# A change to a kernel

A Trainium2 kernel in Tile. Each change is traced through the code before it is run; then its result is given, and at the end why.

## The inputs

From the reference program:

~~~python
D_MODEL = 1024
BATCH = 1
SEQ = 512
DEPTH = 1
CHUNK = 64
Q_BLOCK = 128
N_HEADS_A = 4
HEAD_DIM_A = 128
D_QK_A = 2 * N_HEADS_A * HEAD_DIM_A
D_V_A = 2 * N_HEADS_A * HEAD_DIM_A
D_CONV = D_MODEL
CONV_WIDTH = 3
N_BUCKETS = 32
MAX_DISTANCE = 128
N_GROUPS = 4
EXPERTS_PER_GROUP = 8
N_EXPERTS = N_GROUPS * EXPERTS_PER_GROUP
TOP_K = 2
D_EXPERT = 512
MOE_BLOCK = 512
LN_EPS = 1e-5
RMS_EPS = 1e-6
DEEPNORM_ALPHA = (2.0 * DEPTH) ** 0.25
DEEPNORM_BETA = (8.0 * DEPTH) ** -0.25
N_IN = 2 * D_QK_A + D_V_A + 3 * D_CONV + 2 * D_MODEL
SPLITS = (D_QK_A, 2 * D_QK_A, 2 * D_QK_A + D_V_A,
          2 * D_QK_A + D_V_A + D_CONV, 2 * D_QK_A + D_V_A + 2 * D_CONV,
          2 * D_QK_A + D_V_A + 3 * D_CONV, 2 * D_QK_A + D_V_A + 3 * D_CONV + D_MODEL)
kernel_name = 'hybrid_diffattn_shortconv_hiermoe_deepnorm'
~~~

The reference program's inputs, by name, type and shape:

~~~text
x: float32 [1, 512, 1024]
ln_in_g: float32 [1024]
ln_in_b: float32 [1024]
w_in: float32 [1, 1024, 8192]
b_gate: float32 [1, 2, 1024]
lambda_q: float32 [1, 2, 128]
lambda_k: float32 [1, 2, 128]
subln_g: float32 [1, 256]
rel_bias: float32 [32, 4]
conv_w: float32 [1, 3, 1, 1024]
w_a_proj: float32 [1, 1024, 1024]
w_b_proj: float32 [1, 1024, 1024]
w_o: float32 [1, 1024, 1024]
ln1_g: float32 [1, 1024]
ln1_b: float32 [1, 1024]
w_group: float32 [1, 1024, 4]
b_group: float32 [1, 4]
w_sub: float32 [1, 4, 1024, 8]
b_sub: float32 [1, 4, 8]
w_gate_e: float32 [1, 32, 1024, 512]
w_up_e: float32 [1, 32, 1024, 512]
w_down_e: float32 [1, 32, 512, 1024]
ln2_g: float32 [1, 1024]
ln2_b: float32 [1, 1024]
~~~

## The kernel

This version passes the check below. Parts that the changes do not touch are left out, as marked.

~~~python
from contextlib import ExitStack
import numpy as np
import concourse.bass as bass
import concourse.tile as tile
from concourse import mybir
from concourse._compat import with_exitstack
from concourse.masks import make_identity
F32 = mybir.dt.float32
F32R = mybir.dt.float32r
BF = mybir.dt.bfloat16
I32 = mybir.dt.int32
AF = mybir.ActivationFunctionType
OP = mybir.AluOpType
AX = mybir.AxisListType
PE, ACT, DVE = mybir.EngineType.PE, mybir.EngineType.Activation, mybir.EngineType.DVE
PSUM = bass.MemoryType.PSUM
DRAM = bass.MemoryType.DRAM
S, D = 512, 1024
NT = S // 128
KC = D // 128
H = 4
NE, DE = 32, 512
ALPHA = 2.0 ** 0.25
LAM_INIT = 0.8 - 0.6
SCALE = 128.0 ** -0.5
NEG = -1e30
NPAGE = 22
NDIFF = 640
EARLY = 2
NP = NE // 2
AHEAD = 14
@with_exitstack
def block(ctx: ExitStack, tc, a, out, dump=None, stop=None):
    nc = tc.nc
    ctx.enter_context(tc.manual_schedule())
    pages = ctx.enter_context(tc.tile_pool(name="pages", bufs=NPAGE))
    small = ctx.enter_context(tc.tile_pool(name="small", bufs=1))
    dram = ctx.enter_context(tc.tile_pool(name="dram", bufs=1, space=DRAM))
    mix = ExitStack()
    work = mix.enter_context(tc.tile_pool(name="work", bufs=2))
    def page(name, shape=(128, 2048), dt=F32):
        return pages.tile(list(shape), dt, name=name, tag="pg")
    class Late:
        def __init__(self, name, dt):
            self.name, self.dt, self.pages = name, dt, {}
        def at(self, k):
            i = k // 4
            if i not in self.pages:
                self.pages[i] = page(f"{self.name}{i}", (128, 4, S), self.dt)
            return self.pages[i][:, k % 4, :]
    def rows_of(w):
        return w.rearrange("(k p) c -> p k c", p=128)
    def rsqrt_steps(dst, src, eps, scale, name):
        v = work.tile([128, 1], F32, name=name + "_v")
        i = work.tile([128, 1], I32, name=name + "_i")
        t = work.tile([128, 1], F32, name=name + "_t")
        y = i.bitcast(F32)
        nc.vector.tensor_scalar(v, src, scale, eps, op0=OP.mult, op1=OP.add)
# ... lines 59 to 71 left out
        yield
    def together(*gens, until=None):
        gens = list(gens)
        while gens and (until is None or until in gens):
            gens = [g for g in gens if next(g, "end") != "end"]
        return gens
    HALF = (slice(0, 512), slice(512, 1024))
    def norm_stats(t):
        st = work.tile([128, 4, 6], F32, name="ln_st")
        for i in range(2):
            nc.vector.bn_stats(st[:, i], t[:, HALF[i]])
        return st[:, 0:2]
    def norm_steps(st):
        mv = work.tile([128, 2], F32, name="ln_mv")
        rs = work.tile([128, 1], F32, name="ln_rs")
        nc.vector.bn_aggr(mv, st)
        yield mv, rs
        yield from rsqrt_steps(rs, mv[:, 1:2], 1e-5, 1.0, "ln")
    def normalize(t, mv, rs, g, b):
        for h in HALF:
            nc.vector.scalar_tensor_tensor(t[:, h], t[:, h], mv[:, 0:1], g[:, h], op0=OP.subtract, op1=OP.mult)
            nc.vector.scalar_tensor_tensor(t[:, h], t[:, h], rs, b[:, h], op0=OP.mult, op1=OP.add)
    def layer_norm(t, g, b, st, lead, *others):
        steps = norm_steps(st)
        mv, rs = next(steps)
        for _ in range(lead):
            next(steps)
        rest = together(steps, *others, until=steps)
        normalize(t, mv, rs, g, b)
        together(*rest)
    U = [page(f"u{i}", (128, 2, D)) for i in range(2)]
# ... lines 103 to 105 left out
    early = mix.enter_context(tc.tile_pool(name="early", bufs=1))
    relb = early.tile([32, H], F32, name="relb")
# ... lines 108 to 118 left out
    ident = small.tile([128, 128], F32, name="ident")
    make_identity(nc, ident)
    ones = small.tile([128, 128], F32, name="ones")
    nc.gpsimd.memset(ones, 1.0)
    class Unit:
        def __init__(self, src, name):
            self.src, self.name = src, name
        def load(self):
            self.raw = page("raw_" + self.name, (128, KC, 256))
            nc.sync.dma_start(self.raw, self.src)
        def split(self, eng=nc.vector, first=nc.vector):
            self.hi = page("hi_" + self.name, (128, KC, 256), F32R)
            self.lo = page("lo_" + self.name, (128, KC, 256), F32R)
            for k, eng in ((slice(0, 4), first), (slice(4, 8), eng)):
                nc.scalar.copy(self.hi[:, k], self.raw[:, k])
                eng.tensor_sub(self.lo[:, k], self.raw[:, k], self.hi[:, k].bitcast(F32))
    def win_unit(col):
        return Unit(w_in[:, :, col:col + 256], f"in{col}")
    units = [win_unit(2048 + 256 * j) for j in range(4)]
# ... lines 138 to 141 left out
    wa, wb, wo = rows_of(a["w_a_proj"][0]), rows_of(a["w_b_proj"][0]), rows_of(a["w_o"][0])
# ... lines 143 to 152 left out
    NU = len(units)
    state = {"load": 0, "split": 0}
    def prep(load_to, split_to, *engs):
        while state["load"] < min(load_to, NU):
            units[state["load"]].load()
            state["load"] += 1
        while state["split"] < min(split_to, NU):
            units[state["split"]].split(*engs)
            state["split"] += 1
    class Experts:
        def __init__(self):
            self.free, self.next, self.tiles = 0, 0, {}
            two = "(h g s) (p k) f -> s h p g k f"
            self.g, self.u = (a[n][0].rearrange(two, h=2, g=2, k=KC) for n in ("w_gate_e", "w_up_e"))
            self.d = a["w_down_e"][0].rearrange("(h g s) (j p) c -> s h p j g c", h=2, g=2, p=128)
            self.order = [(i, kind, n) for i in range(NP)
                          for kind, n in [(c, n) for n in range(4) for c in "gu"] + [("d", n) for n in range(4)]]
        def load(self, more=0):
            self.free += more
            while self.free and self.next < len(self.order):
                i, kind, n = self.order[self.next]
                src = getattr(self, kind)[i // 2, i % 2]
                if kind == "d":
                    t = page(f"w{kind}{i}_{n}", (128, 2, D))
                    nc.sync.dma_start(t, src[:, n])
                else:
                    t = page(f"w{kind}{i}_{n}", (128, 2, 2, DE))
                    nc.sync.dma_start(t, src[:, :, 2 * n:2 * n + 2])
                self.tiles[i, kind, n] = t
                self.next += 1
                self.free -= 1
        view = staticmethod(lambda ap: ap.rearrange("p (s g) -> p g s", g=4))
    experts = Experts()
    att = mix.enter_context(tc.tile_pool(name="att", bufs=2))
    ps_mm = mix.enter_context(tc.tile_pool(name="ps_mm", bufs=3, space=PSUM))
    ps_lg = mix.enter_context(tc.tile_pool(name="ps_lg", bufs=2, space=PSUM))
    ps_tp = mix.enter_context(tc.tile_pool(name="ps_tp", bufs=2, space=PSUM))
    ps_pv = mix.enter_context(tc.tile_pool(name="ps_pv", bufs=1, space=PSUM))
# ... lines 191 to 194 left out
    UTH = [page(f"uth{i}", (128, 4, S), F32R) for i in range(2)]
    UTL = [page(f"utl{i}", (128, 4, S), F32R) for i in range(2)]
    uth = lambda k: UTH[k // 4][:, k % 4, :]
    utl = lambda k: UTL[k // 4][:, k % 4, :]
    def transpose_split(src, dst_h, dst_l, tt):
        for i in range(2):
            ps = ps_tp.tile([128, 512], F32, name="tp")
            for k in range(4):
                nc.tensor.transpose(ps[:, k * 128:(k + 1) * 128],
                                    src[:, (i * 4 + k) * 128:(i * 4 + k + 1) * 128], ident)
            psv = ps.rearrange("p (k t) -> p k t", k=4)
            o = dst_h[i][:, :, tt * 128:(tt + 1) * 128]
            nc.scalar.copy(o, psv)
            nc.vector.tensor_sub(dst_l[i][:, :, tt * 128:(tt + 1) * 128], psv, o.bitcast(F32))
    V = [page(f"v{i}", (128, 2, D)) for i in range(2)]
    def tok_group(unit, lh, ll, tt, dst):
        ps = ps_mm.tile([128, 512], F32, name="mm")
        o = ps[:, 0:256]
        sl = slice(tt * 128, (tt + 1) * 128)
        for k in range(KC):
            nc.tensor.matmul(o, lh(k)[:, sl], unit.hi[:, k], start=(k == 0), stop=False)
            nc.tensor.matmul(o, ll(k)[:, sl], unit.hi[:, k], start=False, stop=False)
            nc.tensor.matmul(o, lh(k)[:, sl], unit.lo[:, k], start=False, stop=(k == KC - 1))
        dst(o)
    def v_group(j, tt):
        tok_group(units[j], uth, utl, tt,
                  lambda o: nc.vector.tensor_copy(V[tt // 2][:, tt % 2, j * 256:(j + 1) * 256], o))
    def normalize_apart(t, mv, rs, g, b):
        nb = work.tile([128, 1], F32, name="ln_nb")
        nc.vector.scalar_tensor_tensor(nb, mv[:, 0:1], -1.0, rs, op0=OP.mult, op1=OP.mult)
        for h in HALF:
            nc.scalar.activation(t[:, h], t[:, h], AF.Identity, scale=rs, bias=nb)
            nc.gpsimd.tensor_mul(t[:, h], t[:, h], g[:, h])
        yield
        for h in HALF:
            nc.vector.tensor_add(t[:, h], t[:, h], b[:, h])
    moments = {}
    def input_steps(tt):
        steps = norm_steps(norm_stats(u(tt)))
        moments[tt] = next(steps)
        yield
        yield from steps
    def apart(tt):
        return normalize_apart(u(tt), *moments[tt], g_in, b_in)
    biases = [page(f"bias{i}", (128, 2, 1024)) for i in range(2)]
    def bias_tile(h):
        for c in (slice(0, 512), slice(512, 640)):
            ps = ps_lg.tile([128, 512], F32, name="lg")
            o = ps[:, 0:c.stop - c.start]
            nc.tensor.matmul(o, relb_b[:, h], onehot[:, c])
            nc.scalar.copy(biases[h // 2][:, h % 2, c], o)
    def skew_bias(h):
        scr = dram.tile([128, NDIFF + 1], F32, name=f"scr{h}")
        nc.sync.dma_start(scr[:, 0:NDIFF], biases[h // 2][:, h % 2, 0:NDIFF])
        skew = scr.rearrange("p c -> (p c)")[127:127 + 128 * NDIFF].rearrange("(p c) -> p c", c=NDIFF)
        nc.sync.dma_start(BT[:, h], skew[:, 0:512])
        nc.gpsimd.memset(BT[0:64, h, 448:512], NEG)
# ... lines 252 to 291 left out
    wr = early.tile([128, KC, 36], F32, name="wr")
    rbias = early.tile([128, 36], F32, name="rbias")
    rrow = early.tile([1, 36], F32, name="rrow")
# ... lines 295 to 302 left out
    lam2 = early.tile([1, 4], F32, name="lam2")
# ... lines 304 to 309 left out
    pcol = early.tile([128, 42], F32, name="pcol")
    ps = ps_tp.tile([128, 512], F32, name="tp")
# ... lines 312 to 314 left out
    nlam = early.tile([128, 1], F32, name="nlam")
    ps = ps_tp.tile([128, 512], F32, name="tp")
    nc.tensor.matmul(ps[:, 0:1], ones[0:1, :], lam2[:, 3:4])
    nc.vector.tensor_copy(nlam, ps[:, 0:1])
    ps = ps_tp.tile([128, 512], F32, name="tp")
    nc.tensor.matmul(ps[:, 0:36], ones[0:1, :], rrow)
    nc.vector.tensor_copy(rbias, ps[:, 0:36])
    PV = ps_pv.tile([128, 2, 256], F32, name="pv")
    qk = {}
    NEXT = object()
    OTH, OTL = Late("oth", F32R), Late("otl", F32R)
    oth, otl = OTH.at, OTL.at
    def attention(h, qb):
        t = qk[h]
        W = (qb + 1) * 128
        P = att.tile([128, 2, 512], F32, name="p", bufs=3)
        lg = [ps_lg.tile([128, 512], F32, name="lg") for _ in range(2)]
        sm = work.tile([128, 8], F32, name="sm", bufs=6)
# ... lines 333 to 350 left out
        ps = ps_tp.tile([128, 512], F32, name="tp")
        for kt in range(qb + 1):
            nc.tensor.transpose(ps[:, kt * 128:(kt + 1) * 128], P[:, 0, kt * 128:(kt + 1) * 128], ident)
        pt = att.tile([128, 512], F32, name="pt")
# ... lines 355 to 361 left out
        o = att.tile([128, 2, 256], F32, name="o")
# ... lines 363 to 367 left out
        ps = ps_tp.tile([128, 512], F32, name="tp")
        sl = slice(qb * 128, (qb + 1) * 128)
# ... lines 370 to 382 left out
        def __init__(self):
            self.todo, self.run = [], []
        def step(self):
            if self.todo:
                self.run.append(attention(*self.todo.pop(0)))
            going, self.run = self.run, []
            while going:
                for g in list(going):
                    s = next(g, "end")
                    if s is not None:
                        going.remove(g)
                        if s is NEXT:
                            self.run.append(g)
    behind = Behind()
    def col_group(unit, c, xh, xl, dst):
        ps = ps_mm.tile([128, 512], F32, name="mm")
        sl = slice(c * 128, (c + 1) * 128)
        for k in range(KC):
            nc.tensor.matmul(ps, unit.hi[:, k, sl], xh(k), start=(k == 0), stop=False)
            nc.tensor.matmul(ps, unit.hi[:, k, sl], xl(k), start=False, stop=False)
            nc.tensor.matmul(ps, unit.lo[:, k, sl], xh(k), start=False, stop=(k == KC - 1))
        dst(ps)
    prep(6, 3)
    BT = page("bias_t", (128, H, 512))
    for tt in range(NT):
# ... lines 408 to 412 left out
    for tt in range(NT):
# ... lines 414 to 419 left out
        for kind in range(2):
# ... lines 421 to 433 left out
    M = Late("m", F32)
# ... lines 435 to 456 left out
    iota1 = small.tile([128, 128], F32, name="iota1")
    nc.gpsimd.iota(iota1, pattern=[[1, 128]], base=1, channel_multiplier=0,
                   allow_small_or_imprecise_dtypes=True)
    desc = small.tile([128, NE], F32, name="desc")
    nc.gpsimd.iota(desc, pattern=[[-1, NE]], base=NE, channel_multiplier=0,
                   allow_small_or_imprecise_dtypes=True)
    tri = early.tile([128, 128], BF, name="tri")
    onesb = early.tile([128, 128], BF, name="onesb")
# ... lines 465 to 467 left out
    row1 = small.tile([128, 1], F32, name="row1")
    nc.gpsimd.iota(row1, pattern=[[0, 1]], base=1, channel_multiplier=1,
                   allow_small_or_imprecise_dtypes=True)
    pairs = small.tile([NP, NP], BF, name="pairs")
    nc.gpsimd.tensor_copy(pairs, ident[0:NP, 0:NP])
    expert_no = small.tile([128, NE], F32, name="expert_no")
    nc.gpsimd.iota(expert_no, pattern=[[1, 8], [8, 4]], base=0, channel_multiplier=0,
                   allow_small_or_imprecise_dtypes=True)
    XH, XL = [], []
    part = lambda t, tt: t[tt // 2][:, tt % 2, :]
    RK = small.tile([128, NT, NE], F32, name="rk")
    G = small.tile([128, NT, NE], F32, name="g")
    GP = small.tile([128, NT, NP], F32, name="gp")
    POS = small.tile([128, NT, NP], F32, name="pos")
    POST = small.tile([NP, S], BF, name="post")
    MEM = early.tile([128, NT, NE], BF, name="mem")
    CNT = small.tile([128, NE], F32, name="cnt")
    CAP = small.tile([128, NE], F32, name="cap")
    SEL = small.tile([1, NP], I32, name="sel")
    czh, czl = Late("czh", F32R).at, Late("czl", F32R).at
    for j in range(4):
        T = page(f"conv{j}", (128, 4, S))
        def after_cc(c, o):
            nc.scalar.copy(T[:, c], o)
        def after_ch(c, o):
            k = 2 * j + c
            z, y = T[:, c], T[:, 2 + c]
            tap = lambda i: pcol[:, 16 + 8 * i + k:17 + 8 * i + k]
            nc.vector.tensor_mul(z, o, z)
            nc.scalar.activation(y, z, AF.Identity, scale=tap(2))
            nc.vector.scalar_tensor_tensor(y[:, 1:], z[:, :S - 1], tap(1), y[:, 1:],
                                           op0=OP.mult, op1=OP.add)
            nc.vector.scalar_tensor_tensor(y[:, 2:], z[:, :S - 2], tap(0), y[:, 2:],
                                           op0=OP.mult, op1=OP.add)
        def after_cb(c, o):
            k = 2 * j + c
            y = T[:, 2 + c]
            nc.vector.tensor_mul(y, o, y)
            nc.scalar.copy(czh(k), y)
            nc.vector.tensor_sub(czl(k), y, czh(k).bitcast(F32))
# ... lines 508 to 514 left out
    SB = Late("sb", F32)
# ... lines 516 to 531 left out
            def after_yb(o):
                nc.vector.tensor_mul(sb(k), o, sb(k))
                (nc.vector if k == KC - 1 else nc.gpsimd).tensor_add(m(k), m(k), sb(k))
                nc.scalar.copy(mth(k), m(k))
                nc.vector.tensor_sub(mtl(k), m(k), mth(k).bitcast(F32))
# ... lines 537 to 544 left out
    def o_group(j, tt):
        dst = u(tt)[:, j * 256:(j + 1) * 256]
        if j == 0:
            stats[tt] = work.tile([128, 4, 6], F32, name="ln_st")
        def to(o):
            nc.vector.scalar_tensor_tensor(dst, dst, ALPHA, o, op0=OP.mult, op1=OP.add)
            nc.vector.bn_stats(stats[tt][:, j], dst)
        tok_group(units[ui + j], mth, mtl, tt, to)
    rows, gates = {}, {}
    def turn_x(tt):
# ... lines 555 to 558 left out
        xt = att.tile([128, KC, 128], F32, name="xt", tag="p", bufs=3)
        for i in range(2):
            ps = ps_tp.tile([128, 512], F32, name="tp")
# ... lines 562 to 566 left out
    def parts_x(tt):
        x2 = u(tt)
        xk = x2.rearrange("t (p k) -> t k p", k=KC)
        h, l = (part(t, tt).rearrange("t (k p) -> t k p", k=KC) for t in (XH, XL))
        nc.scalar.copy(h, xk)
        nc.gpsimd.tensor_sub(l, xk, h.bitcast(F32))
        nc.gpsimd.tensor_scalar(x2, x2, ALPHA, None, op0=OP.mult)
    def logits(tt):
        xt = rows[tt]
        ps = ps_pv.tile([128, 256], F32, name="pv")
        for k in range(KC):
            nc.tensor.matmul(ps[:, 0:36], xt[:, k, :], wr[:, k, :], start=(k == 0), stop=(k == KC - 1))
        rows[tt] = ps[:, 0:36]
    grouped = lambda ap: ap.rearrange("p (g s) -> p g s", g=4)
    def gate_steps(tt):
        L = work.tile([128, 36], F32, name="L", bufs=1)
        nc.vector.tensor_add(L, rows.pop(tt), rbias)
        yield
        w = work.tile([128, 16], F32, name="rw")
        col = lambda i: w[:, i:i + 1]
        t4 = work.tile([128, 4], F32, name="t4", bufs=1)
        no = work.tile([128, 4], F32, name="no", bufs=1)
        ms = work.tile([128, NE], F32, name="ms", bufs=1)
        ky = work.tile([128, NE], F32, name="ky", bufs=1)
        oh = [work.tile([128, NE], F32, name=f"oh{i}") for i in range(2)]
# ... lines 592 to 598 left out
        nc.vector.reduce_max(col(3), no, axis=AX.X)
# ... lines 600 to 618 left out
    def rank(tt):
        mem = MEM[:, tt, :]
        rk = ps_tp.tile([128, 512], F32, name="tp")
        for i in range(tt):
            nc.tensor.matmul(rk[:, 0:NE], onesb, MEM[:, i, :], start=(i == 0), stop=False)
        nc.tensor.matmul(rk[:, 0:NE], tri, mem, start=(tt == 0), stop=True)
        nc.vector.scalar_tensor_tensor(experts.view(RK[:, tt, :]), grouped(rk[:, 0:NE]), 1.0, grouped(mem),
                                       op0=OP.add, op1=OP.mult)
    of_pair = lambda ap: ap.rearrange("p t (i j) -> p t i j", j=2)
    def positions():
        A, B = of_pair(RK)[:, :, :, 0], of_pair(RK)[:, :, :, 1]
        ta, tb, tc_, td = (work.tile([128, NT, NP], F32, name=f"pos{i}", bufs=1) for i in range(4))
# ... lines 631 to 642 left out
    def counts():
        ct = ps_tp.tile([128, 512], F32, name="tp")
        for i in range(NT):
            nc.tensor.matmul(ct[:, 0:NE], onesb, MEM[:, i, :], start=(i == 0), stop=(i == NT - 1))
        nc.vector.tensor_copy(experts.view(CNT), grouped(ct[:, 0:NE]))
        nc.gpsimd.memset(CAP[:, 0::2], 64.0)
        nc.vector.tensor_scalar(CAP[:, 1::2], CNT[:, 0::2], 32.5, 32.0, op0=OP.is_lt, op1=OP.mult)
        nc.vector.tensor_scalar(CAP[:, 1::2], CAP[:, 1::2], 64.0, None, op0=OP.add)
        nc.vector.tensor_scalar(SEL, CNT[0:1, 0::2], 32.5, None, op0=OP.is_lt)
    def ratio(tt):
        w, _ = gates[tt]
        nc.scalar.activation(w[:, 9:10], w[:, 8:9], AF.Exp)
    def weight_steps(tt):
        w, oh = gates.pop(tt)
        col = lambda i: w[:, i:i + 1]
        g = experts.view(G[:, tt, :])
        nc.vector.scalar_tensor_tensor(col(10), col(9), 1.0, col(2), op0=OP.add, op1=OP.mult)
# ... lines 660 to 666 left out
        yield
    def slots(dst, j, tt):
        nc.vector.tensor_tensor(dst, iota1.unsqueeze(1).to_broadcast([128, 2, 128]),
                                POS[:, tt, 2 * j:2 * j + 2].unsqueeze(2).to_broadcast([128, 2, 128]),
                                op=OP.is_equal)
# ... lines 672 to 674 left out
    for tt in range(NT):
# ... lines 676 to 717 left out
    work = ctx.enter_context(tc.tile_pool(name="late", bufs=2))
    mw = ctx.enter_context(tc.tile_pool(name="mw", bufs=2))
    ps_y = ctx.enter_context(tc.tile_pool(name="ps_y", bufs=1, space=PSUM))
    ps_x = ctx.enter_context(tc.tile_pool(name="ps_x", bufs=4, space=PSUM))
    ps_gu = ctx.enter_context(tc.tile_pool(name="ps_gu", bufs=1, space=PSUM))
    GU = [ps_gu.tile([128, DE], F32, name=f"gu{i}") for i in range(2)]
    Y = [ps_y.tile([128, 512], F32, name=f"y{i}") for i in range(2)]
    bank = lambda: ps_x.tile([128, 512], F32, name="x")
    disp, weight = {}, {}
    def dispatch(j):
        S_ = mw.tile([128, NT, 2, 128], F32R, name="S", bufs=1)
        for tt in range(NT):
            slots(S_[:, tt], j, tt)
        XG = page(f"xg{j}", (128, KC, 256))
        disp[j] = XG
        yield
        for k in range(KC):
            if k % 2 == 0:
                ps = bank()
            o = ps[:, (k % 2) * 256:(k % 2) * 256 + 256]
            sl = slice(k * 128, (k + 1) * 128)
            for tt in range(NT):
                nc.tensor.matmul(o, part(XH, tt)[:, sl], S_[:, tt], start=(tt == 0), stop=False)
                nc.tensor.matmul(o, part(XL, tt)[:, sl], S_[:, tt], start=False, stop=(tt == NT - 1))
            if k % 2:
                nc.scalar.copy(XG[:, k - 1:k + 1], ps.rearrange("p (k s) -> p k s", k=2))
                yield
        ps = bank()
        for i in range(2):
            for tt in range(NT):
                nc.tensor.matmul(ps[:, 2 * i:2 * i + 2], S_[:, tt, i].bitcast(F32), GP[:, tt, 2 * j:2 * j + 2],
                                 start=(tt == 0), stop=(tt == NT - 1))
        w = mw.tile([128, 4], F32, name="w")
        nc.scalar.copy(w, ps[:, 0:4])
        for i in range(2):
            weight[2 * j + i] = w[:, 3 * i:3 * i + 1]
        yield
    def select(i):
        return nc.values_load(SEL[0:1, i:i + 1], engines=(PE,), min_val=0, max_val=1,
                              skip_runtime_bounds_check_because="a comparison's result")
    def of_rows(t, sel, p):
        t = t[:, bass.ds(sel, 1)] if p == 0 else t[:, p // 2:p // 2 + 1]
        return t.rearrange("p o c -> p (o c)")
    def up(i, sel):
        base = i % 2 * 128
        for k in range(KC):
            for t, kind in zip(GU, "gu"):
                w = experts.tiles[i, kind, k // 2][:, :, k % 2]
                for p in range(4):
                    nc.tensor.matmul(t[32 * p:32 * p + 32], disp[i // 2][:, k, base + 32 * p:base + 32 * p + 32],
                                     of_rows(w, sel, p), start=(k == 0), stop=(k == KC - 1))
            if k % 2:
                experts.load(2)
            yield
    def act(gate, up_, w):
        h = mw.tile([128, DE], F32, name="h", bufs=1)
        nc.scalar.activation(h, gate, AF.Silu)
        nc.vector.scalar_tensor_tensor(h, h, w, up_, op0=OP.mult, op1=OP.mult)
        return h
    def turn(h):
        ps = bank()
        for f in range(4):
            nc.tensor.transpose(ps[:, f * 128:(f + 1) * 128], h[:, f * 128:(f + 1) * 128], ident)
        ht = mw.tile([128, 4, 128], F32, name="ht")
        nc.scalar.copy(ht, ps.rearrange("p (f s) -> p f s", f=4))
        return ht
    def down(i, sel, ht):
        for f in range(4):
            for hf in range(2):
                w = experts.tiles[i, "d", f][:, :, HALF[hf]]
                for p in range(4):
                    nc.tensor.matmul(Y[hf][32 * p:32 * p + 32], ht[:, f, 32 * p:32 * p + 32],
                                     of_rows(w, sel, p), start=(f == 0), stop=(f == 3))
        experts.load(4)
    def parts_y(ys):
        YS = mw.tile([128, 2, D], F32R, name="ys", bufs=1)
        for c, y in zip(HALF, ys):
            nc.scalar.copy(YS[:, 0, c], y)
        for c, y in zip(HALF, ys):
            nc.vector.tensor_sub(YS[:, 1, c], y, YS[:, 0, c].bitcast(F32))
        return YS
    def rows_of(i):
        ps = bank()
        nc.tensor.matmul(ps, pairs[:, i:i + 1].to_broadcast([NP, 128]), POST)
        st = mw.tile([128, S], F32R, name="st", bufs=1)
        nc.vector.tensor_scalar(st, ps, row1, None, op0=OP.is_equal)
        return st
    def combine(st, YS):
        for tt in range(NT):
            for c in HALF:
                ps = bank()
                for n in range(2):
                    nc.tensor.matmul(ps, st[:, tt * 128:(tt + 1) * 128], YS[:, n, c], start=(n == 0), stop=(n == 1))
                o = u(tt)[:, c]
                nc.vector.tensor_add(o, o, ps)
                yield
    def advance(gen, n=99):
        for _ in range(n):
            if gen is None or next(gen, "end") == "end":
                return
    NCH = small.tile([128, NE], F32, name="nch")
    START = small.tile([128, NE], F32, name="start")
    NPASS = small.tile([1, 1], I32, name="npass")
    OVER = small.tile([128, NT, NE], F32, name="over")
    PASS = small.tile([128, 1], F32, name="pass")
    def count_over():
        t, o = (mw.tile([128, NE], F32, name=f"over{i}", bufs=1) for i in range(2))
        nc.gpsimd.tensor_sub(o, CNT, CAP)
        nc.gpsimd.tensor_scalar(NCH, o, 0.5, None, op0=OP.is_gt)
        for n in (128.5, 256.5, 384.5):
            nc.gpsimd.tensor_scalar(t, o, n, None, op0=OP.is_gt)
            nc.gpsimd.tensor_add(NCH, NCH, t)
        nc.gpsimd.tensor_copy(o, NCH)
        for n in (1, 2, 4, 8, 16):
            nc.gpsimd.tensor_copy(t, o)
            nc.gpsimd.tensor_add(o[:, n:], t[:, n:], t[:, :NE - n])
        nc.gpsimd.tensor_sub(START, o, NCH)
        nc.gpsimd.tensor_copy(NPASS, o[0:1, NE - 1:NE])
        nc.gpsimd.tensor_sub(OVER, RK, CAP.unsqueeze(1).to_broadcast([128, NT, NE]))
        nc.gpsimd.memset(PASS, 0.0)
    def one_pass():
        sm = mw.tile([128, 6, NE], F32, name="sm", bufs=1)
        t4 = mw.tile([128, 3, NT], F32, name="t4", bufs=1)
        no = mw.tile([1, 1], I32, name="no", bufs=1)
        big = mw.tile([128, NT, NE], F32, name="big", bufs=1)
        chunk, ind, tmp = sm[:, 0], sm[:, 1], sm[:, 2]
        col = lambda i: sm[:, 3, i:i + 1]
        nc.vector.tensor_scalar(chunk, START, PASS, -1.0, op0=OP.subtract, op1=OP.mult)
        nc.vector.tensor_tensor(tmp, chunk, NCH, op=OP.is_lt)
        nc.vector.scalar_tensor_tensor(ind, chunk, -0.5, tmp, op0=OP.is_gt, op1=OP.mult)
        nc.vector.tensor_scalar(PASS, PASS, 1.0, None, op0=OP.add)
        nc.vector.tensor_mul(tmp, ind, expert_no)
        nc.vector.reduce_sum(col(0), tmp, axis=AX.X)
        nc.vector.tensor_copy(no, col(0)[0:1])
        ev = nc.values_load(no[0:1, 0:1], min_val=0, max_val=NE - 1)
        pages_ = {}
        for n in range(2):
            for c, w in (("g", "w_gate_e"), ("u", "w_up_e")):
                t = page(f"over{c}{n}", (128, 4, DE))
                nc.sync.dma_start(t, a[w][0].rearrange("e (p k) f -> e p k f", k=KC)[bass.ds(ev, 1), :, 4 * n:4 * n + 4])
                pages_[c, n] = t
        for n in range(2):
            t = page(f"overd{n}", (128, 2, D))
            nc.sync.dma_start(t, a["w_down_e"][0].rearrange("e (j p) c -> e p j c", p=128)[bass.ds(ev, 1), :, 2 * n:2 * n + 2])
            pages_["d", n] = t
        nc.vector.tensor_mul(tmp, ind, chunk)
        nc.vector.reduce_sum(col(1), tmp, axis=AX.X)
        nc.vector.tensor_scalar(col(1), col(1), 128.0, None, op0=OP.mult)
        each = ind.unsqueeze(1).to_broadcast([128, NT, NE])
        nc.vector.tensor_tensor(big, OVER, each, op=OP.mult)
        nc.vector.reduce_sum(t4[:, 0], big, axis=AX.X)
        nc.vector.tensor_scalar(t4[:, 0], t4[:, 0], col(1), None, op0=OP.subtract)
        nc.vector.tensor_tensor(big, experts_g, each, op=OP.mult)
        nc.vector.reduce_sum(t4[:, 1], big, axis=AX.X)
        so = mw.tile([128, NT, 128], F32R, name="so", tag="S", bufs=1)
        for tt in range(NT):
            nc.vector.tensor_scalar(so[:, tt], iota1, t4[:, 0, tt:tt + 1], None, op0=OP.is_equal)
        xt = page("over_x", (128, KC, 128))
        for n in range(2):
            ps = bank()
            for k in range(4):
                o = ps[:, k * 128:(k + 1) * 128]
                sl = slice((4 * n + k) * 128, (4 * n + k + 1) * 128)
                for tt in range(NT):
                    nc.tensor.matmul(o, part(XH, tt)[:, sl], so[:, tt], start=(tt == 0), stop=False)
                    nc.tensor.matmul(o, part(XL, tt)[:, sl], so[:, tt], start=False, stop=(tt == NT - 1))
            nc.scalar.copy(xt[:, 4 * n:4 * n + 4], ps.rearrange("p (k s) -> p k s", k=4))
        ps = bank()
        for tt in range(NT):
            nc.tensor.matmul(ps[:, 0:2], so[:, tt].bitcast(F32), t4[:, 1, tt:tt + 1].to_broadcast([128, 2]),
                             start=(tt == 0), stop=(tt == NT - 1))
        w = mw.tile([128, 4], F32, name="w")
        nc.scalar.copy(w[:, 0:2], ps[:, 0:2])
        ps = bank()
        for tt in range(NT):
            nc.tensor.transpose(ps[:, tt * 128:(tt + 1) * 128], so[:, tt].bitcast(F32), ident)
        st = mw.tile([128, S], F32R, name="st2", bufs=1)
        nc.scalar.copy(st, ps)
        gu = [bank() for _ in range(2)]
        for k in range(KC):
            for t, c in zip(gu, "gu"):
                nc.tensor.matmul(t, xt[:, k], pages_[c, k // 4][:, k % 4], start=(k == 0), stop=(k == KC - 1))
        ht = turn(act(*gu, w[:, 0:1]))
        ys = [bank() for _ in range(2)]
        for f in range(4):
            for t, c in zip(ys, HALF):
                nc.tensor.matmul(t, ht[:, f], pages_["d", f // 2][:, f % 2, c], start=(f == 0), stop=(f == 3))
        advance(combine(st, parts_y(ys)))
    experts_g = G
    POS_T = bank()
    for tt in range(NT):
        nc.tensor.transpose(POS_T[0:NP, tt * 128:(tt + 1) * 128], POS[:, tt], ident)
    nc.scalar.copy(POST, POS_T[0:NP])
    coming = dispatch(0)
    advance(coming, 2)
    sels = {0: select(0)}
    steps = up(0, sels[0])
    for _ in range(3):
# ... lines 916 to 919 left out
    for i in range(NP):
# ... lines 921 to 925 left out
        advance(steps)
        h = act(*GU, weight[i])
        if i == 0:
            count_over()
        else:
            st = rows_of(i - 1)
            adding = combine(st, YS)
        if i == NP - 1:
            gb_2 = page("gb_2", (128, 2, D))
            nc.sync.dma_start(gb_2[:, 0], a["ln2_g"].to_broadcast([128, D]))
            nc.sync.dma_start(gb_2[:, 1], a["ln2_b"].to_broadcast([128, D]))
        for _ in range(2):
            advance(coming, 1)
            advance(adding, 3)
        ht = turn(h)
        advance(adding, 2)
        if i % 2:
            advance(coming)
        if i == NP - 1:
            npass = nc.values_load(NPASS[0:1, 0:1], min_val=0, max_val=16)
            with tc.If(npass > 0):
                with tc.For_i(0, npass):
                    one_pass()
        down(i, sels[i], ht)
        YS = parts_y(Y)
        if i + 1 < NP:
            steps = up(i + 1, sels[i + 1])
    last_rows = rows_of(NP - 1)
    last_banks = [*GU, *(bank() for _ in range(4)), *Y]
    banks = {}
    mv = work.tile([128, NT, 2], F32, name="mv2", bufs=1)
    rs = work.tile([128, NT], F32, name="rs2", bufs=1)
    nb = work.tile([128, NT], F32, name="nb2", bufs=1)
    def sums(tt):
        banks[tt] = last_banks[2 * tt:2 * tt + 2]
        for h, ps in zip(HALF, banks[tt]):
            nc.tensor.matmul(ps, ident, u(tt)[:, h], start=True, stop=False)
        st = work.tile([128, 2, 6], F32, name="st2", bufs=3)
        yield
        for hf, ps in enumerate(banks[tt]):
            for i in range(2):
                nc.tensor.matmul(ps, last_rows[:, tt * 128:(tt + 1) * 128], YS[:, i, HALF[hf]],
                                 start=False, stop=(i == 1))
            nc.vector.bn_stats(st[:, hf], ps)
            yield
        nc.vector.bn_aggr(mv[:, tt], st)
        yield
    def halves_on_vector(tt):
        return HALF if tt == NT - 1 else HALF[1:]
    def centre(tt):
        for h in halves_on_vector(tt):
            nc.vector.scalar_tensor_tensor(u(tt)[:, h], banks[tt][h.start // 512], mv[:, tt, 0:1], gb_2[:, 0, h],
                                           op0=OP.subtract, op1=OP.mult)
            yield
    def send(tt, h, eng=nc.sync):
        eng.dma_start(out[0, tt * 128:(tt + 1) * 128, h], u(tt)[:, h])
    def scale(tt):
# ... lines 983 to 1000 left out
    def deviation(tt):
        c = slice(tt, tt + 1)
        yield from rsqrt_steps(rs[:, c], mv[:, tt, 1:2], 1e-5, 1.0, "ln2")
        nc.vector.scalar_tensor_tensor(nb[:, c], mv[:, tt, 0:1], -1.0, rs[:, c], op0=OP.mult, op1=OP.mult)
        yield
    def both(*gens):
        for _ in range(4):
            for g in gens:
                next(g)
        return gens
# ... lines 1011 to 1019 left out
def t5_onehot():
    rel = np.arange(NDIFF, dtype=np.int32) - (S - 1)
    n = np.abs(rel)
    nf = np.maximum(n, 1).astype(np.float32)
    large = 8 + (np.log(nf / np.float32(8)) / np.float32(np.log(16.0)) * np.float32(8)).astype(np.int32)
    large = np.minimum(large, 15)
    b = np.where(rel > 0, 16, 0) + np.where(n < 8, n, large)
    return (b[None, :] == np.arange(32)[:, None]).astype(np.float32)
def kernel(**inputs):
# ... lines 1029 to 1033 left out
    a = {n: nc.dram_tensor("in_" + n, v.shape, mybir.dt.from_np(v.dtype), kind="ExternalInput").ap()
         for n, v in arrays.items()}
    out = nc.dram_tensor("out", (1, S, D), F32, kind="ExternalOutput").ap()
# ... lines 1037 to 1041 left out
~~~

## The check

Each version is built for the chip and then run in the instruction-level simulator with its race detector on. The run must end, and the outputs must be finite and agree with the reference within bounds. A version can fail by a data race, a semaphore race, a deadlock, NaN or inf, wrong values, a read of memory that it has not written, or a refusal by the build. The simulator fills memory that was never written with NaN and refuses most reads of bytes that still belong to an earlier tile. Tile gives a tile its slot at its first write; tiles of one tag take their slots in the order in which the code first writes them, while other ready work may be reordered; a deadlock over slots is found when the kernel is built. The race detector takes semaphore waits and drains, with what follows from them, as order. Queue order serves between TensorE's matmuls and transposes, except in the row-tile case below; on another engine it does not order a compute instruction's write after an earlier compute instruction's read, whatever the distance. It also counts as data races, when nothing orders them, two engines on one PSUM bank and 32-partition quadrant, reads included; two matmuls from different row tiles of one tiling mode into one bank and quadrant; and two Pool instructions in which different Q7 cores both read or both write the same 16 partitions, the cores being counted from each operand's start partition. A wait on an engine's compute instruction covers its earlier compute instructions. Most reads of SBUF or PSUM bytes last written under another tensor's name are refused, padding included.

## Change 1, to the kernel above

~~~diff
--- before.py
+++ after.py
@@ -159,6 +159,16 @@
         while state["split"] < min(split_to, NU):
             units[state["split"]].split(*engs)
             state["split"] += 1
+    def one_expert(ev, kind, n):
+        if kind == "d":
+            t = page(f"over{kind}{n}", (128, 2, D))
+            src = a["w_down_e"][0].rearrange("e (j p) c -> e p j c", p=128)[bass.ds(ev, 1), :, 2 * n:2 * n + 2]
+        else:
+            t = page(f"over{kind}{n}", (128, 4, DE))
+            src = a[{"g": "w_gate_e", "u": "w_up_e"}[kind]][0].rearrange("e (p k) f -> e p k f", k=KC)
+            src = src[bass.ds(ev, 1), :, 4 * n:4 * n + 4]
+        nc.sync.dma_start(t, src)
+        return t
     class Experts:
         def __init__(self):
             self.free, self.next, self.tiles = 0, 0, {}
@@ -167,17 +177,20 @@
             self.d = a["w_down_e"][0].rearrange("(h g s) (j p) c -> s h p j g c", h=2, g=2, p=128)
             self.order = [(i, kind, n) for i in range(NP)
                           for kind, n in [(c, n) for n in range(4) for c in "gu"] + [("d", n) for n in range(4)]]
+            self.order[-4:] = [("over", c, n) for n in range(2) for c in "gu"] + self.order[-4:] + \
+                [("over", "d", n) for n in range(2)]
         def load(self, more=0):
             self.free += more
             while self.free and self.next < len(self.order):
                 i, kind, n = self.order[self.next]
-                src = getattr(self, kind)[i // 2, i % 2]
-                if kind == "d":
+                if i == "over":
+                    t = one_expert(self.over, kind, n)
+                elif kind == "d":
                     t = page(f"w{kind}{i}_{n}", (128, 2, D))
-                    nc.sync.dma_start(t, src[:, n])
+                    nc.sync.dma_start(t, self.d[i // 2, i % 2][:, n])
                 else:
                     t = page(f"w{kind}{i}_{n}", (128, 2, 2, DE))
-                    nc.sync.dma_start(t, src[:, :, 2 * n:2 * n + 2])
+                    nc.sync.dma_start(t, getattr(self, kind)[i // 2, i % 2][:, :, 2 * n:2 * n + 2])
                 self.tiles[i, kind, n] = t
                 self.next += 1
                 self.free -= 1
@@ -725,22 +738,33 @@
     bank = lambda: ps_x.tile([128, 512], F32, name="x")
     disp, weight = {}, {}
     def dispatch(j):
-        S_ = mw.tile([128, NT, 2, 128], F32R, name="S", bufs=1)
+        SO = mw.tile([128, NT, 384], F32R, name="S", bufs=1)
+        S_ = SO[:, :, 0:256].rearrange("p t (i s) -> p t i s", i=2)
         for tt in range(NT):
             slots(S_[:, tt], j, tt)
         XG = page(f"xg{j}", (128, KC, 256))
         disp[j] = XG
+        more = j == NP // 2 - 1
+        if more:
+            one_hot(SO[:, :, 256:384])
+            over["x"] = mw.tile([128, KC, 64], F32, name="xo", bufs=1)
         yield
         for k in range(KC):
-            if k % 2 == 0:
+            if k % 2 == 0 or more:
                 ps = bank()
-            o = ps[:, (k % 2) * 256:(k % 2) * 256 + 256]
+            c = 0 if more else k % 2 * 256
+            o = ps[:, c:c + (320 if more else 256)]
             sl = slice(k * 128, (k + 1) * 128)
             for tt in range(NT):
-                nc.tensor.matmul(o, part(XH, tt)[:, sl], S_[:, tt], start=(tt == 0), stop=False)
-                nc.tensor.matmul(o, part(XL, tt)[:, sl], S_[:, tt], start=False, stop=(tt == NT - 1))
+                r = SO[:, tt, 0:320 if more else 256]
+                nc.tensor.matmul(o, part(XH, tt)[:, sl], r, start=(tt == 0), stop=False)
+                nc.tensor.matmul(o, part(XL, tt)[:, sl], r, start=False, stop=(tt == NT - 1))
+            if more:
+                nc.scalar.copy(XG[:, k], ps[:, 0:256])
+                nc.scalar.copy(over["x"][:, k], ps[:, 256:320])
+            elif k % 2:
+                nc.scalar.copy(XG[:, k - 1:k + 1], ps.rearrange("p (k s) -> p k s", k=2))
             if k % 2:
-                nc.scalar.copy(XG[:, k - 1:k + 1], ps.rearrange("p (k s) -> p k s", k=2))
                 yield
         ps = bank()
         for i in range(2):
@@ -751,6 +775,8 @@
         nc.scalar.copy(w, ps[:, 0:4])
         for i in range(2):
             weight[2 * j + i] = w[:, 3 * i:3 * i + 1]
+        if more:
+            rows_over(SO[:, :, 256:384])
         yield
     def select(i):
         return nc.values_load(SEL[0:1, i:i + 1], engines=(PE,), min_val=0, max_val=1,
@@ -771,15 +797,17 @@
             yield
     def act(gate, up_, w):
         h = mw.tile([128, DE], F32, name="h", bufs=1)
+        h = h[:, 0:gate.shape[1]]
         nc.scalar.activation(h, gate, AF.Silu)
         nc.vector.scalar_tensor_tensor(h, h, w, up_, op0=OP.mult, op1=OP.mult)
         return h
     def turn(h):
         ps = bank()
-        for f in range(4):
+        n = h.shape[1]
+        for f in range(n // 128):
             nc.tensor.transpose(ps[:, f * 128:(f + 1) * 128], h[:, f * 128:(f + 1) * 128], ident)
         ht = mw.tile([128, 4, 128], F32, name="ht")
-        nc.scalar.copy(ht, ps.rearrange("p (f s) -> p f s", f=4))
+        nc.scalar.copy(ht[:, 0:n // 128], ps[:, 0:n].rearrange("p (f s) -> p f s", s=128))
         return ht
     def down(i, sel, ht):
         for f in range(4):
@@ -815,17 +843,22 @@
         for _ in range(n):
             if gen is None or next(gen, "end") == "end":
                 return
+    over = {}
     NCH = small.tile([128, NE], F32, name="nch")
     START = small.tile([128, NE], F32, name="start")
     NPASS = small.tile([1, 1], I32, name="npass")
+    NO = small.tile([1, 1], I32, name="no")
     OVER = small.tile([128, NT, NE], F32, name="over")
     PASS = small.tile([128, 1], F32, name="pass")
+    PLACE = small.tile([128, 2, NT], F32, name="place")
+    HALF_ROWS = small.tile([128, 2], F32, name="half_rows")
+    experts_g = G
     def count_over():
         t, o = (mw.tile([128, NE], F32, name=f"over{i}", bufs=1) for i in range(2))
         nc.gpsimd.tensor_sub(o, CNT, CAP)
         nc.gpsimd.tensor_scalar(NCH, o, 0.5, None, op0=OP.is_gt)
-        for n in (128.5, 256.5, 384.5):
-            nc.gpsimd.tensor_scalar(t, o, n, None, op0=OP.is_gt)
+        for n in range(1, 7):
+            nc.gpsimd.tensor_scalar(t, o, 64.0 * n + 0.5, None, op0=OP.is_gt)
             nc.gpsimd.tensor_add(NCH, NCH, t)
         nc.gpsimd.tensor_copy(o, NCH)
         for n in (1, 2, 4, 8, 16):
@@ -835,10 +868,10 @@
         nc.gpsimd.tensor_copy(NPASS, o[0:1, NE - 1:NE])
         nc.gpsimd.tensor_sub(OVER, RK, CAP.unsqueeze(1).to_broadcast([128, NT, NE]))
         nc.gpsimd.memset(PASS, 0.0)
-    def one_pass():
-        sm = mw.tile([128, 6, NE], F32, name="sm", bufs=1)
-        t4 = mw.tile([128, 3, NT], F32, name="t4", bufs=1)
-        no = mw.tile([1, 1], I32, name="no", bufs=1)
+        nc.gpsimd.tensor_scalar(HALF_ROWS[:, 1:2], row1, 64.5, None, op0=OP.is_gt)
+        nc.gpsimd.tensor_scalar(HALF_ROWS[:, 0:1], row1, 64.5, None, op0=OP.is_lt)
+    def next_pass():
+        sm = mw.tile([128, 4, NE], F32, name="sm", bufs=1)
         big = mw.tile([128, NT, NE], F32, name="big", bufs=1)
         chunk, ind, tmp = sm[:, 0], sm[:, 1], sm[:, 2]
         col = lambda i: sm[:, 3, i:i + 1]
@@ -848,62 +881,82 @@
         nc.vector.tensor_scalar(PASS, PASS, 1.0, None, op0=OP.add)
         nc.vector.tensor_mul(tmp, ind, expert_no)
         nc.vector.reduce_sum(col(0), tmp, axis=AX.X)
-        nc.vector.tensor_copy(no, col(0)[0:1])
-        ev = nc.values_load(no[0:1, 0:1], min_val=0, max_val=NE - 1)
-        pages_ = {}
-        for n in range(2):
-            for c, w in (("g", "w_gate_e"), ("u", "w_up_e")):
-                t = page(f"over{c}{n}", (128, 4, DE))
-                nc.sync.dma_start(t, a[w][0].rearrange("e (p k) f -> e p k f", k=KC)[bass.ds(ev, 1), :, 4 * n:4 * n + 4])
-                pages_[c, n] = t
-        for n in range(2):
-            t = page(f"overd{n}", (128, 2, D))
-            nc.sync.dma_start(t, a["w_down_e"][0].rearrange("e (j p) c -> e p j c", p=128)[bass.ds(ev, 1), :, 2 * n:2 * n + 2])
-            pages_["d", n] = t
+        nc.vector.tensor_copy(NO, col(0)[0:1])
         nc.vector.tensor_mul(tmp, ind, chunk)
         nc.vector.reduce_sum(col(1), tmp, axis=AX.X)
-        nc.vector.tensor_scalar(col(1), col(1), 128.0, None, op0=OP.mult)
+        nc.vector.tensor_scalar(col(1), col(1), 64.0, None, op0=OP.mult)
         each = ind.unsqueeze(1).to_broadcast([128, NT, NE])
         nc.vector.tensor_tensor(big, OVER, each, op=OP.mult)
-        nc.vector.reduce_sum(t4[:, 0], big, axis=AX.X)
-        nc.vector.tensor_scalar(t4[:, 0], t4[:, 0], col(1), None, op0=OP.subtract)
+        nc.vector.reduce_sum(PLACE[:, 0], big, axis=AX.X)
+        nc.vector.tensor_scalar(PLACE[:, 0], PLACE[:, 0], col(1), None, op0=OP.subtract)
         nc.vector.tensor_tensor(big, experts_g, each, op=OP.mult)
-        nc.vector.reduce_sum(t4[:, 1], big, axis=AX.X)
-        so = mw.tile([128, NT, 128], F32R, name="so", tag="S", bufs=1)
+        nc.vector.reduce_sum(PLACE[:, 1], big, axis=AX.X)
+    def expert_of_pass(**kw):
+        return nc.values_load(NO[0:1, 0:1], min_val=0, max_val=NE - 1, **kw)
+    def one_hot(dst):
         for tt in range(NT):
-            nc.vector.tensor_scalar(so[:, tt], iota1, t4[:, 0, tt:tt + 1], None, op0=OP.is_equal)
-        xt = page("over_x", (128, KC, 128))
-        for n in range(2):
-            ps = bank()
-            for k in range(4):
-                o = ps[:, k * 128:(k + 1) * 128]
-                sl = slice((4 * n + k) * 128, (4 * n + k + 1) * 128)
-                for tt in range(NT):
-                    nc.tensor.matmul(o, part(XH, tt)[:, sl], so[:, tt], start=(tt == 0), stop=False)
-                    nc.tensor.matmul(o, part(XL, tt)[:, sl], so[:, tt], start=False, stop=(tt == NT - 1))
-            nc.scalar.copy(xt[:, 4 * n:4 * n + 4], ps.rearrange("p (k s) -> p k s", k=4))
+            nc.vector.tensor_scalar(dst[:, tt].rearrange("p (c s) -> p c s", c=2),
+                                    iota1[:, 0:64].unsqueeze(1).to_broadcast([128, 2, 64]),
+                                    PLACE[:, 0, tt:tt + 1], None, op0=OP.is_equal)
+    def rows_over(so):
+        twice = [so[:, tt].bitcast(F32) for tt in range(NT)]
         ps = bank()
         for tt in range(NT):
-            nc.tensor.matmul(ps[:, 0:2], so[:, tt].bitcast(F32), t4[:, 1, tt:tt + 1].to_broadcast([128, 2]),
+            nc.tensor.matmul(ps[:, 0:2], twice[tt], PLACE[:, 1, tt:tt + 1].to_broadcast([128, 2]),
                              start=(tt == 0), stop=(tt == NT - 1))
-        w = mw.tile([128, 4], F32, name="w")
-        nc.scalar.copy(w[:, 0:2], ps[:, 0:2])
+        over["w"] = mw.tile([128, 2], F32, name="wo", bufs=1)
+        nc.scalar.copy(over["w"], ps[:, 0:2])
         ps = bank()
         for tt in range(NT):
-            nc.tensor.transpose(ps[:, tt * 128:(tt + 1) * 128], so[:, tt].bitcast(F32), ident)
-        st = mw.tile([128, S], F32R, name="st2", bufs=1)
-        nc.scalar.copy(st, ps)
-        gu = [bank() for _ in range(2)]
+            nc.tensor.matmul(ps[:, tt * 128:(tt + 1) * 128], twice[tt], ident)
+        over["st"] = page("over_st", (128, 2, S), F32R)
+        for c in range(2):
+            nc.vector.tensor_scalar(over["st"][:, c], ps, HALF_ROWS[:, c:c + 1], None, op0=OP.mult)
+    def up_over(x, w):
+        gu = [bank()[:, 0:256] for _ in range(2)]
         for k in range(KC):
-            for t, c in zip(gu, "gu"):
-                nc.tensor.matmul(t, xt[:, k], pages_[c, k // 4][:, k % 4], start=(k == 0), stop=(k == KC - 1))
-        ht = turn(act(*gu, w[:, 0:1]))
-        ys = [bank() for _ in range(2)]
+            for t, kind in zip(gu, "gu"):
+                for p in range(4):
+                    nc.tensor.matmul(t[32 * p:32 * p + 32], x[:, k, p % 2 * 32:p % 2 * 32 + 32],
+                                     w[kind, k // 4][:, k % 4, p // 2 * 256:p // 2 * 256 + 256],
+                                     start=(k == 0), stop=(k == KC - 1))
+        return gu
+    def down_over(ht, w):
+        y = bank()
         for f in range(4):
-            for t, c in zip(ys, HALF):
-                nc.tensor.matmul(t, ht[:, f], pages_["d", f // 2][:, f % 2, c], start=(f == 0), stop=(f == 3))
-        advance(combine(st, parts_y(ys)))
-    experts_g = G
+            for p in range(4):
+                nc.tensor.matmul(y[32 * p:32 * p + 32], ht[:, f % 2, f // 2 * 64 + p % 2 * 32:f // 2 * 64 + p % 2 * 32 + 32],
+                                 w["d", f // 2][:, f % 2, HALF[p // 2]], start=(f == 0), stop=(f == 3))
+        return y
+    def parts_over(YO, y):
+        nc.scalar.copy(YO[:, 0], y)
+        nc.vector.tensor_sub(YO[:, 1], y, YO[:, 0].bitcast(F32))
+    def other_pass():
+        next_pass()
+        ev = expert_of_pass()
+        w = {(c, n): one_expert(ev, c, n) for n in range(2) for c in "gud"}
+        SO = mw.tile([128, NT, 384], F32R, name="S", bufs=1)
+        one_hot(SO[:, :, 0:128])
+        rows_over(SO[:, :, 0:128])
+        x = mw.tile([128, KC, 64], F32, name="xo", bufs=1)
+        ps = bank()
+        for k in range(KC):
+            o = ps[:, k * 64:(k + 1) * 64]
+            sl = slice(k * 128, (k + 1) * 128)
+            for tt in range(NT):
+                nc.tensor.matmul(o, part(XH, tt)[:, sl], SO[:, tt, 0:64], start=(tt == 0), stop=False)
+                nc.tensor.matmul(o, part(XL, tt)[:, sl], SO[:, tt, 0:64], start=False, stop=(tt == NT - 1))
+        nc.scalar.copy(x, ps.rearrange("p (k s) -> p k s", k=KC))
+        ht = turn(act(*up_over(x, w), over["w"][:, 0:1]))
+        YO = page("over_y", (128, 2, 512), F32R)
+        parts_over(YO, down_over(ht, w))
+        for tt in range(NT):
+            for i, c in enumerate(HALF):
+                ps = bank()
+                for n in range(2):
+                    nc.tensor.matmul(ps, over["st"][:, i, tt * 128:(tt + 1) * 128], YO[:, n],
+                                     start=(n == 0), stop=(n == 1))
+                nc.vector.tensor_add(u(tt)[:, c], u(tt)[:, c], ps)
     POS_T = bank()
     for tt in range(NT):
         nc.tensor.transpose(POS_T[0:NP, tt * 128:(tt + 1) * 128], POS[:, tt], ident)
@@ -927,7 +980,11 @@
         h = act(*GU, weight[i])
         if i == 0:
             count_over()
-        else:
+        if i == 2:
+            next_pass()
+            experts.over = expert_of_pass(engines=(mybir.EngineType.SP,),
+                                          skip_runtime_bounds_check_because="the number of an expert")
+        if i:
             st = rows_of(i - 1)
             adding = combine(st, YS)
         if i == NP - 1:
@@ -937,19 +994,37 @@
         for _ in range(2):
             advance(coming, 1)
             advance(adding, 3)
-        ht = turn(h)
+        if i < NP - 1:
+            ht = turn(h)
         advance(adding, 2)
         if i % 2:
             advance(coming)
-        if i == NP - 1:
+        if i < NP - 1:
+            down(i, sels[i], ht)
+        if i == NP - 2:
             npass = nc.values_load(NPASS[0:1, 0:1], min_val=0, max_val=16)
-            with tc.If(npass > 0):
-                with tc.For_i(0, npass):
-                    one_pass()
-        down(i, sels[i], ht)
-        YS = parts_y(Y)
-        if i + 1 < NP:
+            tc.mark_branch_hint_location("other passes", hint=(npass > 1), engines=[PE])
+        if i < NP - 1:
+            YS = parts_y(Y)
             steps = up(i + 1, sels[i + 1])
+    last_rows = rows_of(NP - 1)
+    YO = page("over_y", (128, 2, 512), F32R)
+    nc.gpsimd.memset(YO.bitcast(F32), 0.0)
+    over_w = {(c, n): experts.tiles["over", c, n] for n in range(2) for c in "gud"}
+    over_st = over["st"]
+    with tc.If(npass > 0) as some:
+        gu = up_over(over["x"], over_w)
+        ht = turn(h)
+        h = act(*gu, over["w"][:, 0:1])
+        down(NP - 1, sels[NP - 1], ht)
+        y = down_over(turn(h), over_w)
+        parts_over(YO, y)
+        with tc.If(npass > 1, label="other passes"):
+            with tc.For_i(1, npass):
+                other_pass()
+    with some.Else():
+        down(NP - 1, sels[NP - 1], turn(h))
+    YS = parts_y(Y)
     last_rows = rows_of(NP - 1)
     last_banks = [*GU, *(bank() for _ in range(4)), *Y]
     banks = {}
@@ -964,6 +1039,7 @@
         yield
         for hf, ps in enumerate(banks[tt]):
             for i in range(2):
+                nc.tensor.matmul(ps, over_st[:, hf, tt * 128:(tt + 1) * 128], YO[:, i], start=False, stop=False)
                 nc.tensor.matmul(ps, last_rows[:, tt * 128:(tt + 1) * 128], YS[:, i, HALF[hf]],
                                  start=False, stop=(i == 1))
             nc.vector.bn_stats(st[:, hf], ps)
~~~

### Trace

1. Hunks in order.
 - `one_expert(ev, kind, n)`: six-page loader, tag "pg", dynamic DRAM index, sync queue.
 - `Experts.order`: four "over" g/u entries before the last four "d" entries, two "over" d entries after them; `load` branches on `i == "over"`.
 - `dispatch`: tile tag "S" widened to [128, 4, 384]; for j = 7 an extra one-hot, banks of 320 columns, new tile "xo", then `rows_over`.
 - `act`, `turn`: widths taken from the operand; tags "h" (bufs=1), "ht" (bufs=2).
 - Small tiles NO, PLACE, HALF_ROWS; the loop in `count_over` uses six thresholds.
 - `one_pass` becomes `next_pass`, `one_hot`, `rows_over`, `up_over`, `down_over`, `parts_over`, `other_pass`; tags "wo", "xo", "big", "over_st"/"over_y" pages.
 - Main loop: `next_pass` at i == 2; the last turn/down leave the loop for an If/Else with a nested If and For_i.
 - `sums`: one more matmul from `over_st` and `YO`.

2. Does the loader know the expert in time? The order grows from 192 to 198 entries; the "over" entries begin at index 188. `experts.over` is set at i == 2. If the initial credit is AHEAD = 14 (its call is left out), after three experts 14 + 36 = 50 entries are issued. Index 188 comes near i = 14. The attribute exists, and NO was written by `tensor_copy(NO, col(0)[0:1])`.

3. Do credits reach 198? With that same initial 14, after `down(14)`: 14 + 12·15 = 194. `up(15)` adds 8, so all six over pages and d15 are issued. Four credits are left over.

4. Pages before the If. U, XH, XL hold 6. At i = 13 XG6 is finished by `advance(steps)`, so 6 + XG7 + `over_st` + 14 = 22 of 22. At i = 15 XG7 is no longer read; U, XH, XL, gb_2, `over_st`, `over_y` give 9, and d15 plus the over pages give 10: 19. That fits.

5. Column mapping. `up_over` writes row group p from x columns `p % 2 * 32` and weight columns `p // 2 * 256`. p = 0, 1 hold features 0–255 of 64 slots; p = 2, 3 hold 256–511. `turn` makes two 128-column transposes. For f = 3, p = 1 `down_over` reads `ht[:, 1, 64 + 32 : 64 + 64]`, which is features 384–511 of slots 32–63. `w["d", 1][:, 1]` matches. Rows 0–63 of y are output half 0, rows 64–127 half 1.
 `HALF_ROWS` splits row1 = 1..128 at 64.5, so `over_st[:, hf]` masks the right rows. The values agree.

6. The PSUM widths: 320 fp32 is 1280 bytes, within a 2 KiB bank. In `rows_over` the four [128, 128] products fill one bank, each group in its own columns and closed before the next starts. As the Trainium skill's PSUM page puts it, `first_mm` clears bits and leaves data, so finished columns stay. `up_over` uses K = 128 with four output quadrants: one row tile, different column tiles.

7. Zero case. With no overflow `ind` is 0, so PLACE is 0, and iota1 starts at 1: the one-hot is all zero. YO is cleared by `nc.gpsimd.memset(YO.bitcast(F32), 0.0)`, SBUF, legal for GpSimd. The extra matmuls in `sums` add zero.

8. The tail, traced as Python. Both branches are executed by Python while the instructions are recorded:
 `with tc.If(npass > 0) as some:` … `ht = turn(h)` … `h = act(*gu, over["w"][:, 0:1])` … `with some.Else():` `down(NP - 1, sels[NP - 1], turn(h))`.
 Which `h` does the Else see? The assignment in the If rebinds the name. The Else's `turn(h)` therefore takes the [128, 256] overflow tile, not expert 15's [128, 512] tile.

9. First consequence: in the Else, `n = h.shape[1]` is 256, so `turn` writes `ht[:, 0:2]`. `down` then reads `ht[:, f, …]` for f = 0..3. Blocks 2 and 3 of that tile are unwritten, and the source h is written only in the other branch. That would be a bad read when npass is 0; whether it is 0 depends on data.

10. Second consequence: the slots of "h". `h = mw.tile([128, DE], F32, name="h", bufs=1)` gives one slot. Call expert 15's tile h15, the If's tile hA, and the one made by `other_pass` hB.
 - h15 is written before the If and read by `ht = turn(h)` inside it.
 - hA is first written inside the If and read by `down_over(turn(h), over_w)`, and again by the Else's `turn(h)`.
 - hB is first written in `tc.For_i(1, npass)`, inside the If, by `turn(act(*up_over(x, w), over["w"][:, 0:1]))`.
 A tile's release depends on all its accessors, so hA's release depends on the Else's transposes. hB's first write needs that one slot. The For_i lies in the If, and the Else directly follows that If, each scheduled as a unit. So hB waits for hA's release, hA's release waits for the Else, and the Else waits for the If that contains hB.

11. Could something break that cycle? The slot count is 1, hB uses the same tag, and the nested loop is traced whatever npass is at run time. No printed line frees hA earlier. The earlier version avoided it: `ht = turn(h)` stood before the If, so no h was read after one_pass's `act`. The ring closes at build time.

12. Are pages a second place? In the nested loop, d15 is read by both branches' `down(NP - 1, …)`, so its 4 pages stay; 9 + 4 = 13. The six over pages are read only in the If; if they are held to its end, 19 of 22 are taken, and `other_pass` first-writes g0, u0, d0, g1, u1 before `up_over` can finish, needing 5 of 3 slots. If they are released earlier, 13 + 6 + 1 = 20 fits. When an outer tile may be released inside an If is not shown, so this is possible, not certain.

13. Tags "xo", "wo" and "S": the outer tiles are last read in the If or before it, with no later reader in the Else. `over_st` is kept by its own name in `over_st = over["st"]` and occupies its own page. `other_pass` replaces only `over["st"]`. These hinge on the same unshown release rule and add nothing certain.

14. Remaining: `last_rows = rows_of(NP - 1)` is issued twice, with one "st" slot; the first copy has no reader, so its slot passes on after its write. `YS = parts_y(Y)` after the If rewrites the "ys" slot once combine for expert 14 was drained by `advance(adding, …)`: 2·3 + 2 = 8 steps, equal to 4·2 yields. The last yield comes after the last `tensor_add`, so all reads are recorded.
 SBUF growth is about 2 KiB for "S" and 2 KiB for "xo", against the removal of the 2 KiB "st2"; small.

15. Weighing. The rebinding of `h` is the root. Its slot cycle on the single-buffer tag "h" does not depend on the data and would be met while the kernel is built. The unwritten `ht` blocks would come only at run time with npass equal to 0. The page count is a further possible stall of the same kind. The forecast is a deadlock over slots at build, with the bad read as the alternative if the builder lets hA go before the Else.

Verdict before the run: it deadlocks (chance of passing: 6 in 100).

### Result

The version deadlocked.

~~~text
DeadlockException: Deadlock detected!
Tile overg0_8369 (needed by I-8192, BassTileConditionalBlock from kernel.py::1015) is waiting for a slot of tag 'pg' of pool 'pages' (bufs=22); only 19 of that tag's slots are held (by gb_2_8151, over_st_7833, over_y_8190, overd0_8108, overd1_8110, overg0_7960, overg1_8042, overu0_7962, overu1_8044, u0_68, u1_69, wd15_0_8046, wd15_1_8048, wd15_2_8088, wd15_3_8090, xh0_4030, xh2_4433, xl0_4031, xl2_4434), but this control-flow block can't start until as many are free as its body uses.
If the tiles on a line above must be live at the same time, raise bufs= for their tag or give some of them another tag.
  line 1113, in kernel: with tile.TileContext(nc) as tc:
~~~

## Why change 1 failed

Another version passed the same check. Against the failing version (the hunks that bear on the fault; 2 others are left out):

~~~diff
--- before.py
+++ after.py
@@ -159,12 +159,12 @@
         while state["split"] < min(split_to, NU):
             units[state["split"]].split(*engs)
             state["split"] += 1
-    def one_expert(ev, kind, n):
+    def one_expert(ev, kind, n, t=None):
         if kind == "d":
-            t = page(f"over{kind}{n}", (128, 2, D))
+            t = page(f"over{kind}{n}", (128, 2, D)) if t is None else t
             src = a["w_down_e"][0].rearrange("e (j p) c -> e p j c", p=128)[bass.ds(ev, 1), :, 2 * n:2 * n + 2]
         else:
-            t = page(f"over{kind}{n}", (128, 4, DE))
+            t = page(f"over{kind}{n}", (128, 4, DE)) if t is None else t
             src = a[{"g": "w_gate_e", "u": "w_up_e"}[kind]][0].rearrange("e (p k) f -> e p k f", k=KC)
             src = src[bass.ds(ev, 1), :, 4 * n:4 * n + 4]
         nc.sync.dma_start(t, src)
@@ -796,8 +796,8 @@
                 experts.load(2)
             yield
     def act(gate, up_, w):
-        h = mw.tile([128, DE], F32, name="h", bufs=1)
-        h = h[:, 0:gate.shape[1]]
+        n = gate.shape[1]
+        h = mw.tile([128, n], F32, name=f"h{n}", bufs=1)
         nc.scalar.activation(h, gate, AF.Silu)
         nc.vector.scalar_tensor_tensor(h, h, w, up_, op0=OP.mult, op1=OP.mult)
         return h
@@ -904,12 +905,12 @@
         for tt in range(NT):
             nc.tensor.matmul(ps[:, 0:2], twice[tt], PLACE[:, 1, tt:tt + 1].to_broadcast([128, 2]),
                              start=(tt == 0), stop=(tt == NT - 1))
-        over["w"] = mw.tile([128, 2], F32, name="wo", bufs=1)
+        over["w"] = mw.tile([128, 2], F32, name="wo")
         nc.scalar.copy(over["w"], ps[:, 0:2])
         ps = bank()
         for tt in range(NT):
             nc.tensor.matmul(ps[:, tt * 128:(tt + 1) * 128], twice[tt], ident)
-        over["st"] = page("over_st", (128, 2, S), F32R)
+        over["st"] = page("over_st", (128, 4, S), F32R)
         for c in range(2):
             nc.vector.tensor_scalar(over["st"][:, c], ps, HALF_ROWS[:, c:c + 1], None, op0=OP.mult)
     def up_over(x, w):
@@ -931,14 +932,15 @@
     def parts_over(YO, y):
         nc.scalar.copy(YO[:, 0], y)
         nc.vector.tensor_sub(YO[:, 1], y, YO[:, 0].bitcast(F32))
-    def other_pass():
+    def other_pass(w):
         next_pass()
         ev = expert_of_pass()
-        w = {(c, n): one_expert(ev, c, n) for n in range(2) for c in "gud"}
+        for c, n in w:
+            one_expert(ev, c, n, w[c, n])
         SO = mw.tile([128, NT, 384], F32R, name="S", bufs=1)
         one_hot(SO[:, :, 0:128])
         rows_over(SO[:, :, 0:128])
-        x = mw.tile([128, KC, 64], F32, name="xo", bufs=1)
+        x = page("over_x", (128, KC, 64))
         ps = bank()
         for k in range(KC):
             o = ps[:, k * 64:(k + 1) * 64]
@@ -948,7 +950,7 @@
                 nc.tensor.matmul(o, part(XL, tt)[:, sl], SO[:, tt, 0:64], start=False, stop=(tt == NT - 1))
         nc.scalar.copy(x, ps.rearrange("p (k s) -> p k s", k=KC))
         ht = turn(act(*up_over(x, w), over["w"][:, 0:1]))
-        YO = page("over_y", (128, 2, 512), F32R)
+        YO = over["st"][:, 2:4]
         parts_over(YO, down_over(ht, w))
         for tt in range(NT):
             for i, c in enumerate(HALF):
@@ -1008,20 +1010,20 @@
             YS = parts_y(Y)
             steps = up(i + 1, sels[i + 1])
     last_rows = rows_of(NP - 1)
-    YO = page("over_y", (128, 2, 512), F32R)
+    YO = over["st"][:, 2:4]
     nc.gpsimd.memset(YO.bitcast(F32), 0.0)
     over_w = {(c, n): experts.tiles["over", c, n] for n in range(2) for c in "gud"}
     over_st = over["st"]
     with tc.If(npass > 0) as some:
         gu = up_over(over["x"], over_w)
         ht = turn(h)
-        h = act(*gu, over["w"][:, 0:1])
+        h2 = act(*gu, over["w"][:, 0:1])
         down(NP - 1, sels[NP - 1], ht)
-        y = down_over(turn(h), over_w)
+        y = down_over(turn(h2), over_w)
         parts_over(YO, y)
         with tc.If(npass > 1, label="other passes"):
             with tc.For_i(1, npass):
-                other_pass()
+                other_pass(over_w)
     with some.Else():
         down(NP - 1, sels[NP - 1], turn(h))
     YS = parts_y(Y)
~~~

The rule comes from the message: a control-flow block "can't start until as many are free as its body uses". The body of `with tc.If(npass > 0) as some:` includes the nested `other_pass()`, traced once. That takes new "pg" pages: six from `w = {(c, n): one_expert(ev, c, n) ...}`, one `over_st` from `rows_over`, one from `YO = page("over_y", ...)`, eight in all. Held are 19 of 22: u 2, xh and xl 4, gb_2, over_st, over_y, six over pages, four wd15. Three are free, so the block never starts. The four wd15 and six over pages are read in that block's branches, so they are not free before it.

The earlier kernel's `one_pass` needed seven pages, but held neither early-loaded over pages nor `over_st` and `over_y`: its 6 + gb_2 + wd15 make 11, leaving 11 (10 if the last XG still counted).

The repair cures it: `one_expert(ev, c, n, w[c, n])` reloads the outer six, and `YO = over["st"][:, 2:4]` puts YO into the page of `over_st`. The body then takes two new pages, `over_st` and `over_x`, against 18 held and four free.

On a chip. The build stops while the instructions are being ordered, so no program exists and nothing reaches a chip.

The trace in hindsight. The forecast was right. The outcome came by a wrong cause: steps 10, 11 and 15 made the `h` ring the root, a ring that the run does not show, while the message names only "pg". Step 12 had the true place and the right 19 of 22, but left it "possible, not certain".
Step 12, "needing 5 of 3 slots", counts only the pages that `other_pass` first-writes before `up_over` can finish; the body writes eight new pages in all. "13 + 6 + 1 = 20": the eight give 21 if no slot is reused inside the body; either is within 22.
Step 13, "replaces only `over["st"]`": `rows_over` also rebinds `over["w"]`.
The result settles that the over pages still count as held before the block. The rebound `h` is a real second fault, not run; the passing version drops it with `h2` and the tag `h{n}`.

To carry over. When a conditional's operands are prefetched outside it, count for each tag the tiles held at its start plus all the new tiles that its body uses, nested loop included: a sum within bufs lets the block start.
